# A change to a kernel

A Trainium2 kernel in raw Bass. Each change is traced through the code before it is run; then its result is given, and at the end why.

## The inputs

From the reference program:

~~~python
D_MODEL = 2048
BATCH = 1
SEQ = 256
DEPTH = 2
HEAD_DIM = 128
DN_HEADS = 6
DN_CONV = 4
DN_CHUNK = 64
POOL_WINDOWS = (2, 4, 8, 16)
POOL_GROUPS = 4
POOL_GROUP_DIM = 128
SWA_HEADS = 6
SWA_KV_HEADS = 2
SWA_WINDOW = 128
SWA_BLOCK = 128
ROPE_THETA = 10000.0
D_FF = 5632
FFN_CONV = 3
NORM_EPS = 1e-6
DN_W = DN_HEADS * HEAD_DIM
POOL_W = POOL_GROUPS * POOL_GROUP_DIM
SWA_W = SWA_HEADS * HEAD_DIM
SWA_KV_W = SWA_KV_HEADS * HEAD_DIM
MIX_W = DN_W + POOL_W + SWA_W
IN_SIZES = (3 * DN_W, DN_W, DN_HEADS, DN_HEADS, POOL_W, SWA_W, SWA_KV_W, SWA_KV_W)
IN_W = int(sum(IN_SIZES))
IN_OFFSETS = tuple(int(v) for v in np.cumsum(IN_SIZES)[:-1])
kernel_name = "hybrid_parallel_heads_deltanet_pool_swa"
_drawn_inputs = setup_inputs
def setup_inputs(seed: int = 0) -> dict:
    key = jax.random.key(seed)
    ks = jax.random.split(key, 24)
    f32 = jnp.float32
    def nrm(k, shape, scale):
        return jax.random.normal(k, shape, f32) * scale
    def gain(k, shape):
        return 1.0 + 0.02 * jax.random.normal(k, shape, f32)
    x = jax.random.normal(ks[0], (BATCH, SEQ, D_MODEL), f32)
    offs = jax.random.randint(ks[1], (BATCH, 1), 0, 1024)
    positions = (offs + jnp.arange(SEQ)[None, :]).astype(jnp.int32)
    dt = jnp.exp(jax.random.uniform(ks[2], (DEPTH, DN_HEADS), f32, math.log(1e-3), math.log(1e-1)))
    return {
        "x": x,
        "positions": positions,
        "norm_mix_pre": gain(ks[3], (DEPTH, D_MODEL)),
        "w_in": nrm(ks[4], (DEPTH, D_MODEL, IN_W), D_MODEL ** -0.5),
        "dn_conv_w": nrm(ks[5], (DEPTH, DN_CONV, 3 * DN_W), DN_CONV ** -0.5),
        "dn_a_log": jnp.log(jax.random.uniform(ks[6], (DEPTH, DN_HEADS), f32, 1.0, 16.0)),
        "dn_dt_bias": dt + jnp.log(-jnp.expm1(-dt)),
        "dn_norm_w": gain(ks[7], (DEPTH, HEAD_DIM)),
        "pool_w": nrm(ks[8], (DEPTH, POOL_GROUPS, POOL_GROUP_DIM, POOL_GROUP_DIM), POOL_GROUP_DIM ** -0.5),
        "pool_scale": gain(ks[9], (DEPTH, POOL_W)),
        "swa_sinks": nrm(ks[10], (DEPTH, SWA_HEADS), 1.0),
        "w_out": nrm(ks[11], (DEPTH, MIX_W, D_MODEL), MIX_W ** -0.5),
        "norm_mix_post": gain(ks[12], (DEPTH, D_MODEL)),
        "norm_ffn_pre": gain(ks[13], (DEPTH, D_MODEL)),
        "ffn_w_up": nrm(ks[14], (DEPTH, D_MODEL, 2 * D_FF), D_MODEL ** -0.5),
        "ffn_conv_w": nrm(ks[15], (DEPTH, FFN_CONV, 2 * D_FF), FFN_CONV ** -0.5),
        "ffn_conv_b": nrm(ks[16], (DEPTH, 2 * D_FF), 0.01),
        "ffn_w_down": nrm(ks[17], (DEPTH, D_FF, D_MODEL), D_FF ** -0.5),
        "norm_ffn_post": gain(ks[18], (DEPTH, D_MODEL)),
    }
def setup_inputs(seed=0):
    import zlib
    import numpy as np
    out = dict(_drawn_inputs(seed))
    spreads = {}
    factors = {'dn_norm_w': 3.948, 'pool_scale': 3.342, 'ffn_conv_b': 4.825, 'norm_ffn_post': 3.385}
    for name, (base, spread) in spreads.items():
        noise = np.random.default_rng([zlib.crc32(name.encode()), seed]).standard_normal(out[name].shape)
        drawn = base * np.exp(spread * noise) if base else spread * noise
        out[name] = jnp.asarray(drawn.astype(out[name].dtype))
    for name, factor in factors.items():
        out[name] = (out[name] * factor).astype(out[name].dtype)
    return out
~~~

## The kernel

This version passes the check below. Parts that the changes do not touch are left out, as marked.

~~~python
from contextlib import ExitStack
import concourse.bass as bass
import itertools
import numpy as np
from concourse import mybir
F32 = mybir.dt.float32
F32R = mybir.dt.float32r
I32 = mybir.dt.int32
ALU = mybir.AluOpType
ACT = mybir.ActivationFunctionType
AX = mybir.AxisListType
P = 128
D = 2048
T = 256
# ... lines 15 to 19 left out
DN_TILES = 3 * DN_H
DN_TAPS = 4
CH = 64
# ... lines 23 to 47 left out
HEAD = [(COL_SK, 40), (COL_SV, 42), (COL_SQ, 0), (COL_SQ + 256, 2), (COL_SQ + 512, 4)]
# ... lines 49 to 64 left out
TURNED = tuple([(a, 0), (b, 0)] + [(bank, n) for bank in rest for n in range(2)]
# ... lines 66 to 68 left out
FILL_FULL = dict(turned=8, normed=2, products=2, n_turned=1, residual=(1, 1, 1, 1, 1), step=(1, 1, 1, 1, 2), uw=2,
                 states=(0.5, 0.5, 0.5, 0.5), steps=(0.5, 0.5, 0.5), out=2.5, end=0)
FILL_LAST = dict(turned=7, normed=2, products=2, n_turned=1, residual=(1, 1, 1, 1, 1), step=(1, 1, 1, 1, 1), uw=2,
# ... lines 72 to 74 left out
R_PRE, R_FFN, R_DNC, R_PS = 0, KT, 2 * KT, 2 * KT + DN_TAPS * DN_TILES
R_DNW = R_PS + NPOOL
R_ONE = R_DNW + 1
R_FC = R_ONE
R_FB = R_FC + FFN_TAPS * 2 * FT
R_ALL = R_FB + 2 * FT
FROWS = R_ALL - R_ONE
# ... lines 82 to 91 stand in the diff
    same = (i // CH) == (j // CH)
# ... lines 93 to 99 stand in the diff
    c[:, C_SWA + P:C_SWA + 2 * P] = np.where(j > i, 0, far)
    c[:, C_SWA + 2 * P:C_SWA + 3 * P] = np.where(j <= i, 0, far)
    for g, w in enumerate(WINDOWS):
        c[:, C_COR + 16 * g:C_COR + 16 * (g + 1)] = w / np.minimum(np.arange(16) + 1, w)
    freq = (1.0 / np.float32(10000.0) ** (np.arange(0, HD, 2, dtype=np.float32) / np.float32(HD))).astype(np.float32)
    c[:, C_INVF] = np.concatenate([freq, freq])
    c[:, C_SGN] = np.where(np.arange(P) < HD // 2, 1, -1)
    return c
def trunk(nc, a, out):
    with ExitStack() as ctx:
# ... lines 110 to 112 left out
        def sem(name):
            if name not in used:
                used[name] = ctx.enter_context(nc.semaphore(name))
            return used[name]
# ... lines 117 to 128 left out
        scr = sb("scratch", [P, 18, 512])
        const = sb("const", [P, C_ALL])
# ... lines 131 to 140 left out
        vec = sb("vec", [P, 11, 4])
        soft = sb("soft", [P, 4, REP, 2])
        mhalf = sb("mhalf", [P, 16])
        inv_rms = sb("inv_rms", [P, T])
        scaled = sb("scaled", [P, 2, 2, T])
        gate_half = scaled[:, 0, 0, :]
        ps = ctx.enter_context(nc.psum_tensor("ps", [P, 8, 512], F32))
# ... lines 148 to 154 stand in the diff
        w_post = scr[:, 8:12, :]
        squares = scr[:, 12:16, :]
        y_ab = scr[:, 16:18, :].rearrange("p a (b n) -> p a b n", b=2)
        half = scr[:, 0:2, :].rearrange("p a (b n) -> p a b n", b=2)
        summed = scr[:, 2:4, :].rearrange("p a (b n) -> p a b n", b=2)
        (q_s, k_s, v_s, z_s, attn, _, _, kbeg, kdec, vb, pw, resid, u_m, e1, e2, vs, gb, eg_row) = (
            scr[:, i, :] for i in range(18))
        inv, o_m, low_m = v_s, e1, e1
# ... lines 163 to 171 stand in the diff
            return flat_scr.rearrange("p (h b n) -> p h b n", h=2, n=CH)[:, :, 0:3:2, :]
        def halves(ap):
            return ap.rearrange("p (m c n) -> p m c n", m=4, c=2)
        def state_bank(c):
            return 2 if c else 6
        rope_x, roped = scr[:, 0:2, :].rearrange("p a (b n) -> p (a b) n", n=T), scr[:, 2:4, :].rearrange("p a (b n) -> p (a b) n", n=T)
# ... lines 178 to 184 left out
        def mats(ap):
            return ap.rearrange("p (m n) -> p m n", m=4)
        def over(vec4):
            return vec4.unsqueeze(2).broadcast_to([P, 4, P])
# ... lines 189 to 196 left out
        def at(l):
            return slice(l, l + 1)
# ... lines 199 to 211 left out
        def hold(eng, s, value):
            eng.wait_ge(s, value)
            eng.sem_inc(sem("passed"), 1)
# ... lines 215 to 236 left out
        def gates_act(act, l):
# ... lines 238 to 242 left out
            act.activation(heads_all[:, l, 0, :], heads_all[:, l, 0, :], ACT.Exp)
            act.drain()
            act.activation(gtmp[:, 1], gtmp[:, 1], ACT.Ln, bias=1.0).then_inc(sem("gate_ln"), 1)
        def decays_act(act, l):
            act.wait_ge(sem("gate_sums"), l + 1)
            act.activation(gate[:, 3], gate[:, 1], ACT.Exp)
            act.activation(gate[:, 4], gtmp[:, 3], ACT.Exp)
            act.activation(gate[:, 5:7].rearrange("p v h t -> p (v h t)"), ps[:, 7, 24:48],
                           ACT.Exp).then_inc(sem("gate_exp"), 1)
        def swa_act(act, l, kv, more, last, begin):
            v = l * SWA_KV + kv + 1
            act.wait_ge(sem("v_turned"), v)
            act.activation(v_tok, ps[:, 2, 0:T], ACT.Copy).then_inc(sem("v_tok_ready"), 1)
# ... lines 256 to 258 left out
            for i in range(REP):
                for b in range(2):
                    pr = prob[:, i, 0:P] if b == 0 else prob[:, i, P:3 * P]
                    act.activation(pr, pr, ACT.Exp, bias=soft[:, 1, i, b:b + 1],
                                   accum_out=soft[:, 3, i, b:b + 1])
            act.activation(soft[:, 2], soft[:, 2], ACT.Exp).then_inc(sem("exps_done"), 1)
            more(1, 2, 3)
            act.wait_ge(sem("p_turned"), v)
            for i in range(REP):
                ins = act.activation(prob_t[:, i, :], ps[:, 5 + i, 0:3 * P], ACT.Copy)
# ... lines 269 to 274 left out
        def pool_act(act, l):
            act.wait_ge(sem("pool_mixed"), l + 1)
            for g in range(NPOOL):
                ins = act.activation(act_t[:, T_POOL + g, :], ps[:, 3 + 3 * (g // 2), (g % 2) * T:(g % 2 + 1) * T],
                                     ACT.Copy, scale=par_all[:, l, R_PS + g:R_PS + g + 1])
            ins.then_inc(sem("pool_out"), 1)
        def silu_qkv(act, l, g, ahead=0, parts=(0, 1, 2)):
            bufs = ((0, T_QKV), (1, T_QKV + DN_H), (2, T_QKV + 2 * DN_H))
            hold(act, sem("dn_tapped"), l * 9 + 3 * g + (3 * ahead + parts[-1] + 1))
# ... lines 284 to 287 left out
        def delta_act(act, l, g, more, begin, ahead, last=False):
# ... lines 289 to 291 left out
            act.activation(e2, ps[:, 3, :], ACT.Square).then_inc(sem("k_squared"), 1)
            for c in range(2):
                act.activation(halves(e1)[:, :, 1 - c, :], halves(q_s)[:, :, c, :],
                               ACT.Square).then_inc(sem("q_squared"), 1)
            act.wait_ge(sem("delta_out"), v)
            hold(act, sem("evacuated"), l * A_PAIRS + 4 * g + (P_GROUP + 4 + 2))
            act.activation(z_s, act_t[:, bass.ds(2 * g + T_Z, 2), :].rearrange("p a n -> p (a n)"),
                           ACT.Silu).then_inc(sem("dn_silued"), 1)
            act.preload_act_table_set("exp_and_others")
# ... lines 301 to 316 stand in the diff
            begin(1)
            more(11)
            act.wait_ge(sem("uw_done"), v)
            act.activation(u_m, ps[:, 5, :], ACT.Copy).then_inc(sem("u_copied"), 1)
            if not last:
                act.preload_act_table_set("silu_and_others")
            act.wait_ge(sem("attn_ready"), v)
# ... lines 324 to 328 left out
            for c in range(2):
                r = slice(CH * (1 - c), CH * (2 - c))
                act.activation(e2[r, :], ps[r, state_bank(c), :], ACT.Square).then_inc(sem("o_squared"), 1)
            for c in range(2):
                r = slice(CH * (1 - c), CH * (2 - c))
                act.activation(o_m[r, :], ps[r, state_bank(c), :], ACT.Copy).then_inc(sem("o_copied"), 1)
            more(14, 15)
        def gate_x_dve(dve, l):
            dve.drain()
            dve.tensor_tensor(gtmp[:, 0], ba[:, :, DN_H:NBA].rearrange("p t h -> p h t"),
                              heads_all[:, l, 1, :].unsqueeze(2).broadcast_to([P, DN_H, TT]), ALU.add)
            dve.drain().then_inc(sem("gate_x"), 1)
        def gates_dve(dve, l):
# ... lines 342 to 344 left out
            dve.tensor_scalar(gtmp[:, 2], gtmp[:, 2], 1.0, None, ALU.add)
            dve.drain()
            dve.tensor_tensor(gtmp[:, 0], gtmp[:, 0], gtmp[:, 1], ALU.add)
            dve.reciprocal(gate[:, 2], gtmp[:, 2])
            dve.drain()
            dve.scalar_tensor_tensor(gate[:, 0], gtmp[:, 0], -1.0,
                                     heads_all[:, l, 0, :].unsqueeze(2).broadcast_to([P, DN_H, TT]), ALU.mult, ALU.mult)
            dve.drain().then_inc(sem("gate_g_ready"), 1)
        def decays_dve(dve, l):
# ... lines 354 to 356 left out
            dve.tensor_tensor(gtmp[:, 3].rearrange("p h t -> p (h t)"), ps[:, 7, 12:24],
                              gate[:, 1].rearrange("p h t -> p (h t)"), ALU.subtract)
            dve.drain().then_inc(sem("gate_sums"), 1)
        def rope_dve(dve, l, kv):
# ... lines 361 to 363 left out
            for src, c0, n in ((q3, 0, 3), (k1, 3, 1)):
                for to, of in ((0, 64), (64, 0)):
                    dve.tensor_tensor(rope_x[to:to + 64, c0:c0 + n, :], src[of:of + 64],
                                      sin_t[of:of + 64, :].unsqueeze(1).broadcast_to([64, n, T]), ALU.mult)
                dve.tensor_tensor(roped[:, c0:c0 + n, :], src, cos_t[:].unsqueeze(1).broadcast_to([P, n, T]),
                                  ALU.mult)
            dve.drain()
            dve.tensor_tensor(roped, roped, rope_x, ALU.add).then_inc(sem("roped"), 1)
        def swa_dve(dve, l, kv, more, finish, taps):
# ... lines 373 to 381 left out
            sinks = heads_all[:, l, 2, 3 * kv:3 * kv + 3].unsqueeze(2).broadcast_to([P, REP, 2])
# ... lines 383 to 385 left out
            dve.tensor_tensor(soft[:, 2], sinks, soft[:, 0], ALU.subtract)
# ... lines 387 to 390 left out
            dve.tensor_tensor(soft[:, 3], soft[:, 3], soft[:, 2], ALU.add)
# ... lines 392 to 394 left out
            for b, sl in ((0, slice(0, P)), (1, slice(P, 3 * P))):
                n = P * (b + 1)
                dve.tensor_tensor(prob[:, :, sl], prob[:, :, sl],
                                  soft[:, 3, :, b].unsqueeze(2).broadcast_to([P, REP, n]), ALU.mult)
# ... lines 399 to 411 left out
        def delta_dve(dve, l, g, more, finish, taps, windowed=None, second=3):
# ... lines 413 to 417 left out
            G, GC, BETA, EG, KD = (gate_g[:, i, :] for i in range(5))
            dve.tensor_copy(mats(gb), over(G)).then_inc(sem("g_spread"), 1)
            dve.wait_ge(sem("k_squared"), v)
            dve.tensor_reduce(vec[:, 1, :], mats(e2), AX.X, ALU.add)
            dve.tensor_tensor(vec[:, 6, :], BETA, EG, ALU.mult)
            dve.drain()
            dve.tensor_scalar(vec[:, 1, :], vec[:, 1, :], EPS, None, ALU.add)
            dve.drain().then_inc(sem("k_ms"), 1)
            more(0)
            dve.tensor_tensor(mats(kdec), mats(ps[:, 3, :]), over(KD), ALU.mult)
            dve.wait_ge(sem("k_rs"), v)
            dve.tensor_tensor(vec[:, 2, :], vec[:, 3, :], vec[:, 3, :], ALU.mult)
            dve.tensor_tensor(vec[:, 7, :], BETA, vec[:, 3, :], ALU.mult)
            dve.drain()
            dve.tensor_tensor(vec[:, 6, :], vec[:, 6, :], vec[:, 2, :], ALU.mult)
            dve.scalar_tensor_tensor(vec[:, 10, :], BETA, -1.0, vec[:, 2, :], ALU.mult, ALU.mult)
            dve.drain()
            dve.tensor_tensor(mats(kbeg), mats(ps[:, 3, :]), over(vec[:, 6, :]), ALU.mult)
            dve.wait_ge(sem("kv_turned"), 2 * v)
            dve.tensor_tensor(mats(vb), mats(ps[:, 4, :]), over(vec[:, 7, :]), ALU.mult)
# ... lines 438 to 465 stand in the diff
                more(4 + k)
# ... lines 467 to 480 stand in the diff
            taps(1)
            dve.memset(state, 0.0)
            more(10)
            dve.wait_ge(sem("w_done"), v)
            for c in range(2):
                dve.tensor_copy(w_of[:, :, c, :], halves(ps[:, W_BANKS[c], :])[:, :, c, :])
# ... lines 487 to 489 left out
            for n in range(4):
                t, c = n // 2, n % 2
                for h in range(2):
                    m, b = 2 * h + t, c ^ h
                    r = slice(CH * b, CH * (b + 1))
                    dve.wait_ge(sem("ws_done"), 8 * v - 7 + 2 * n + h)
                    dve.tensor_tensor(v_new[r, h * P:(h + 1) * P], mats(u_m)[r, m, :],
                                      mats(ps[r, state_bank(b), :])[:, m, :],
                                      ALU.subtract).then_inc(sem("v_new_ready"), 1)
# ... lines 499 to 504 left out
                if n < 3:
                    for h in range(2):
                        dve.wait_ge(sem("state_add"), 6 * v - 5 + 2 * n + h)
                        sh = state[:, h * P:(h + 1) * P]
                        dve.scalar_tensor_tensor(sh, sh, gate_g[:, 5 + (c ^ h), 2 * h + t:2 * h + t + 1],
                                                 ps[:, 3 + 4 * h, 0:P], ALU.mult,
                                                 ALU.add).then_inc(sem("state_ready"), 1)
# ... lines 512 to 516 left out
            dve.tensor_reduce(vec[:, 8, :], mats(e2), AX.X, ALU.add)
            dve.drain()
            dve.scalar_tensor_tensor(vec[:, 8, :], vec[:, 8, :], 1.0 / HD, vec[:, 4, :], ALU.mult, ALU.add)
# ... lines 520 to 523 left out
            dve.tensor_tensor(mats(o_m), mats(o_m), over(vec[:, 9, :]), ALU.mult).then_inc(sem("o_ready"), 1)
# ... lines 525 to 535 left out
        def gates_pe(pe, l):
            pe.wait_ge(sem("gate_g_ready"), l + 1)
            gm = gate[:, 0].rearrange("p h t -> p (h t)")
            chunk0, chunk1 = (block[:, CH * c:CH * c + 1].broadcast_to([P, P]) for c in range(2))
            for i, w in enumerate((upper, block, chunk0, chunk1)):
                ins = pe.matmul(ps[:, 7, 12 * i:12 * (i + 1)], w, gm, start=True, stop=True)
            ins.then_inc(sem("gate_summed"), 1)
        def swa_pe(pe, l, kv, more):
# ... lines 544 to 546 left out
            for t in range(TT):
                ins = pe.transpose(ps[:, 2, t * P:(t + 1) * P], act_t[:, T_SV + kv, t * P:(t + 1) * P], ident)
# ... lines 549 to 555 left out
            if kv == 0:
                hold(pe, sem("gate_exp"), l + 1)
            pe.wait_ge(sem("p_ready"), v)
            for i in range(REP):
                for b in range(3):
                    ins = pe.transpose(ps[:, 5 + i, b * P:(b + 1) * P], prob[:, i, b * P:(b + 1) * P], ident)
# ... lines 562 to 565 left out
            for i in range(REP):
                bank, c = 3 + i // 2, (i % 2) * T
                pt = prob_t[:, i, :]
                pe.matmul(ps[:, bank, c:c + P], v_tok[:, 0:P], pt[:, 0:P], start=i != 1, stop=True,
                          skip_group_check=True)
                pe.matmul(ps[:, bank, c + P:c + T], v_tok[:, 0:P], pt[:, P:2 * P], start=False, stop=False,
                          skip_group_check=True)
                ins = pe.matmul(ps[:, bank, c + P:c + T], v_tok[:, P:T], pt[:, 2 * P:3 * P], start=False,
                                stop=True, skip_group_check=True)
# ... lines 575 to 583 left out
        def delta_pe(pe, l, g, more, fill, tail=None, begin=False):
            def four(bank, w, r):
                w, r = mats(w), mats(r)
                for m in range(4):
                    ins = pe.matmul(ps[:, bank, m * P:(m + 1) * P], w[:, m, :], r[:, m, :], start=True, stop=True)
                return ins
            def diagonal(bank, w, r):
# ... lines 591 to 597 stand in the diff
                for m in range(4):
                    for c in range(2):
# ... lines 600 to 610 stand in the diff
                    ins = pe.transpose(ps[:, bank, m * P:(m + 1) * P], mats(src)[:, m, :], ident)
                return ins
            v = l * NG + g + 1
            def turn_kv(v):
                for i, src in enumerate((k_s, v_s)):
                    pe.wait_ge(sem("dn_silued"), 4 * v - 2 + i)
                    turn(3 + i, src).then_inc(sem("kv_turned"), 1)
            if begin:
                turn_kv(v)
# ... lines 620 to 631 stand in the diff
            more(fill["normed"])
# ... lines 633 to 648 stand in the diff
                for c in range(2):
                    r = slice(CH * c, CH * (c + 1))
                    ins = pe.matmul(ps[r, 5, m * P:(m + 1) * P], chunk(inv, c)[:, m, :], vb[r, m * P:(m + 1) * P],
                                    start=m == 0, stop=True, skip_group_check=True)
            ins.then_inc(sem("uw_done"), 1)
            more(fill["uw"])
            for n in range(4):
                t, c = n // 2, n % 2
                def rows_of(h):
                    return slice(CH * (c ^ h), CH * ((c ^ h) + 1))
                for h in range(2):
                    m, b = 2 * h + t, c ^ h
                    pe.wait_ge(sem("state_ready"), 8 * v - 7 + 2 * n + h)
                    pe.matmul(ps[:, state_bank(b), m * P:(m + 1) * P],
                              wq[:, m, 2 * b:2 * b + 2, :].rearrange("p c n -> p (c n)"),
                              state[:, h * P:(h + 1) * P], start=True, stop=False,
                              skip_group_check=True).then_inc(sem("ws_done"), 1)
                more(fill["states"][n])
                hold(pe, sem("v_new_ready"), 8 * v - 7 + 2 * n + 1)
                if n < 3:
                    for h in range(2):
                        m = 2 * h + t
                        pe.matmul(ps[:, 3 + 4 * h, 0:P], kdec[rows_of(h), m * P:(m + 1) * P],
                                  v_new[rows_of(h), h * P:(h + 1) * P],
# ... lines 673 to 680 stand in the diff
                    ins.then_inc(sem("o_done"), 1)
                if n < 3:
                    more(fill["steps"][n])
            more(fill["out"])
            pe.wait_ge(sem("o_copied"), 2 * v)
            if tail is None:
# ... lines 687 to 690 left out
            turn(7, o_m).then_inc(sem("o_turned"), 1)
            more(fill["end"])
        def param_loads(l):
# ... lines 694 to 702 left out
            rest = [(rows2[p0:p0 + r1 - r0, l, b, :], src[l, r0:r1, :])
                    for src, r0, r1, b, p0 in ((fc, 0, 128, 0, 0), (fc, 128, 256, 1, 0),
                                               (fc, 256, 264, 2, 0), (fb, 0, 88, 2, 8))]
            rest += [(heads_all[:, l, i, :], a[name][at(l), :].broadcast_to([P, DN_H]))
# ... lines 707 to 709 left out
        def _(sp):
# ... lines 711 to 714 left out
            def first_pair(s):
                dst, src = raw_a[:, 1, 4 * s:4 * s + 4, :], w_in[0, :, 4 * s:4 * s + 4, HEAD[0][0]:HEAD[0][0] + 256]
                if s < 3:
                    sp.dma_start(dst, src).then_inc(sem(f"first_in{s}"), 16)
                else:
                    sp.dma_start(dst, src).then_inc(landed[1], 16)
# ... lines 721 to 723 left out
            def pair(l, q, j, dst, src):
                sp.wait_ge(lo_done, l * SUBS + 8 * j + (4 * q if q < 3 else 4 * q + 4))
                sp.dma_start(dst, src).then_inc(landed[slot(l, q)], 16)
# ... lines 727 to 732 left out
            def post_weights(l, name):
                sp.dma_start(w_post.rearrange("p a n -> p (a n)"),
                             a[name][at(l), :].broadcast_to([P, D])).then_inc(sem("post_w_in"), 16)
            for l in range(DEPTH):
                sp.wait_ge(sem("mixed"), l + 1)
                if l == 0:
# ... lines 739 to 741 left out
                    sp.dma_start(const[:, C_U:C_ALL], a["consts"][:, C_U:C_ALL]).then_inc(sem("const_in"), 16)
                    sp.dma_start(scr[:, 0, 0:T].bitcast(I32),
                                 a["positions"].broadcast_to([P, T])).then_inc(sem("pos_in"), 16)
# ... lines 745 to 788 left out
        def _(pool):
            pool.memset(mhalf[:], -0.5).then_inc(sem("mhalf_set"), 1)
            pool.wait_ge(sem("mhalf_set"), 1)
            def root(dst, src, n, of, value, done):
                pool.wait_ge(sem(of), value)
                pool.tensor_tensor(dst, src, mhalf[:, 0:n], ALU.pow).then_inc(sem(done), 1)
# ... lines 795 to 798 left out
            def windows(l):
                hold(pool, sem("evacuated"), l * A_PAIRS + (N_IN + 2))
                hold(pool, sem("uw_done"), NG * l + NG)
# ... lines 802 to 806 left out
                for i in range(1, NPOOL):
                    src, dst = win[i % 2], win[(i + 1) % 2]
# ... lines 809 to 828 left out
        def _(act):
# ... lines 830 to 832 left out
            def hi_part(l, q, j, s):
# ... lines 834 to 837 left out
                act.activation(w_hi[:, own(q, s), :], raw_part(l, q, s), ACT.Copy).then_inc(hi_done, 1)
# ... lines 839 to 844 left out
            def gate_hi(l):
                act.wait_ge(sem("gates_in"), 16 * l)
                act.activation(gw_hi, gw_k, ACT.Copy).then_inc(hi_done, 4)
            def pre_norm(l, f, col, blocks=range(8), sums=True):
                later = {1: (0, 0), 2: (0, 1), 3: (0, 2), 4: (0, 3), 5: (1, 0), 6: (1, 1)}
                for b in blocks:
                    for k in (2 * b, 2 * b + 1):
                        if k < 2 or k % 2 == 0:
                            act.wait_ge(sem("h_turned"), turned_count(l, f, k))
                        act.activation(h_hi[:, k, :], turned(f, k), ACT.Copy,
                                       scale=par_all[:, l, col + k:col + k + 1]).then_inc(sem("h_hi_done"), 1)
# ... lines 856 to 860 left out
            def post_norm(l, f, hi_next):
                q_last = P_DOWN + N_DOWN - 1 if f else P_OUT + N_OUT - 1
                def square(t, c):
# ... lines 864 to 869 left out
                    bank = bank_of(f, t, c)
# ... lines 871 to 882 left out
            def x_hi(l, q, j, k, subs=None):
                act.wait_ge(sub_used, l * SUBS + 8 * j + (4 * q if subs is None else subs + 4))
                act.activation(h_hi[:, 2 * (q % 2):2 * (q % 2) + 2, :], act_t[:, bass.ds(k, 2), :],
                               ACT.Copy).then_inc(sem("x_hi_done"), 1)
            def out_x_hi(l, xp):
                act.activation(h_hi[:, 2 * xp:2 * xp + 2, :], act_t[:, OUT_TILES[xp]:OUT_TILES[xp] + 2, :],
                               ACT.Copy).then_inc(sem("x_hi_done"), 1)
# ... lines 890 to 894 left out
            act.dma_start(const[:, 0:C_U], a["consts"][:, 0:C_U]).then_inc(sem("ident_in"), 16)
# ... lines 896 to 898 left out
            for l in range(DEPTH):
                if l == 0:
                    for s in range(4):
# ... lines 902 to 905 left out
                        act.activation(w_hi[:, own(1, s), :], raw[:, 1, s * 1024:(s + 1) * 1024],
                                       ACT.Copy).then_inc(hi_done, 1)
# ... lines 908 to 911 left out
                    act.activation(gw_hi, gw_k, ACT.Copy).then_inc(sem("first_gw_hi"), 1)
# ... lines 913 to 917 left out
                for q in range(2, P_GROUP + 1):
                    hi(l, q)
                    if q == 2:
                        act.wait_ge(sub_used, sub_count(l, 0))
                        act.activation(gate_half[0:N2, :], ps[0:N2, GATE_BANK, T:2 * T],
                                       ACT.Copy).then_inc(sem("gate_half"), 1)
                    if l == 0 and q == 3:
                        act.wait_ge(sem("angle_ready"), 1)
                        act.activation(sin_t[:], scr[:, 1, 0:T], ACT.Sin).then_inc(sem("sined"), 1)
                        act.activation(cos_t[:], scr[:, 1, 0:T], ACT.Sin, scale=0.5).then_inc(sem("sined"), 1)
# ... lines 928 to 936 left out
                def conv_begin(q, tile, count):
                    act.wait_ge(sem("conv_scaled"), l * 9 + count)
                    for i in range(2):
                        ins = act.activation(act_t[:, bass.ds(tile + (T_QKV + i), 1), :].rearrange("p a n -> p (a n)"),
                                             scaled[:, q % 2, i, :], ACT.Copy,
                                             scale=par_all[:, l, bass.ds(tile + (R_DNC + 3 * DN_TILES + i), 1)])
# ... lines 943 to 980 left out
                def ffn_half(l, j, ab):
                    act.wait_ge(sub_used, sub_count(l, P_UP + ab, j))
                    act.activation(half[:, ab], up_pair(ab, T), ACT.Copy).then_inc(sem("half_out"), 1)
# ... lines 984 to 1011 left out
        def _(dve):
# ... lines 1013 to 1015 left out
            def lo_part(l, q, j, s):
                dve.wait_ge(hi_done, l * SUBS + 8 * j + (4 * q + s + 1))
                dve.tensor_tensor(w_lo[:, own(q, s), :], raw_part(l, q, s),
                                  w_hi[:, own(q, s), :].bitcast(F32), ALU.subtract).then_inc(lo_done, 1)
            def mean(kind, l, f, t, ssq, ms):
# ... lines 1021 to 1023 left out
                dve.tensor_scalar(small[:, ms + t:ms + t + 1], small[:, ssq + 16 + t:ssq + 17 + t], 1.0 / D, EPS,
                                  ALU.mult, ALU.add).then_inc(sem(kind + "_ms"), 1)
# ... lines 1026 to 1028 left out
            def gate_lo(l):
                dve.wait_ge(hi_done, l * SUBS + 4)
                dve.tensor_tensor(gw_lo, gw_k, gw_hi.bitcast(F32), ALU.subtract).then_inc(lo_done, 4)
            def h_low(l, f, col, b):
                for k in (2 * b, 2 * b + 1):
                    dve.wait_ge(sem("h_hi_done"), 32 * l + (16 * f + (k if b == 0 else 2 * b + 1) + 1))
                    dve.scalar_tensor_tensor(h_lo[:, k, :], turned(f, k), par_all[:, l, col + k:col + k + 1],
                                             h_hi[:, k, :].bitcast(F32), ALU.mult,
                                             ALU.subtract).then_inc(sem("h_lo_done"), 1)
# ... lines 1038 to 1048 left out
            def update_first(l, f):
                dve.wait_ge(sem("post_rs"), 4 * l + (2 * f + 2))
                for i, name in enumerate(("x_first", "x_new1")):
                    xc = x[:, 1, 256 * i:256 * (i + 1)]
                    dve.scalar_tensor_tensor(xc, h_tok[:, 1, 256 * i:256 * (i + 1)], small[:, 45:46], xc,
                                             ALU.mult, ALU.add).then_inc(sem(name), 1)
            def update(l, f, t, c):
# ... lines 1056 to 1058 left out
                dve.scalar_tensor_tensor(xc, h_tok[:, t, c * 512:(c + 1) * 512], small[:, 44 + t:45 + t], xc,
                                         ALU.mult, ALU.add).then_inc(sem(f"x_new{t}"), 1)
            def norm_in(l, f, lo_next, late=lambda t, c: None):
# ... lines 1062 to 1072 left out
                if l == 0 and f == 0:
                    dve.wait_ge(sem("first_gw_hi"), 1)
                    dve.tensor_tensor(gw_lo, gw_k, gw_hi.bitcast(F32), ALU.subtract).then_inc(sem("first_gw_lo"), 1)
                pre_mean(l, f, 0)
                pre_mean(l, f, 1)
            def norm_out(l, f, lo_next):
# ... lines 1079 to 1094 left out
                dve.scalar_tensor_tensor(small[:, 41:42], small[:, 7:8], 1.0 / D, small[:, 21:22], ALU.mult,
                                         ALU.add).then_inc(sem("post_ms"), 1)
# ... lines 1097 to 1118 left out
            def x_lo(l, q, j, k, f, m):
                dve.wait_ge(sem("x_hi_done"), l * (N_OUT + N_DOWN) + f * N_OUT + 2 * j + (m + 1))
                sl = slice(2 * (q % 2), 2 * (q % 2) + 2)
                dve.tensor_tensor(h_lo[:, sl, :], act_t[:, bass.ds(k, 2), :], h_hi[:, sl, :].bitcast(F32),
                                  ALU.subtract).then_inc(sem("x_lo_done"), 1)
            def out_x_lo(l, xp):
                dve.wait_ge(sem("x_hi_done"), l * (N_OUT + N_DOWN) + xp + 1)
                sl = slice(2 * xp, 2 * xp + 2)
                dve.tensor_tensor(h_lo[:, sl, :], act_t[:, OUT_TILES[xp]:OUT_TILES[xp] + 2, :], h_hi[:, sl, :].bitcast(F32),
                                  ALU.subtract).then_inc(sem("x_lo_done"), 1)
# ... lines 1129 to 1169 left out
            for l in range(DEPTH):
# ... lines 1171 to 1173 left out
                def rows(q):
# ... lines 1175 to 1219 left out
                def conv_scale(q, j):
                    dve.wait_ge(sub_used, sub_count(l, q, j))
                    dve.tensor_tensor(scaled[:, q % 2], rows(q), inv_pair, ALU.mult).then_inc(sem("evacuated"), 1)
# ... lines 1223 to 1247 left out
                hold(dve, sem("gate_exp"), l + 1)
# ... lines 1249 to 1276 left out
                for u in range(9, 4 * N_OUT):
                    q, p, _, _ = out_sub(u)
                    lo_part(l, q, 0, p)
                    if u == 9:
                        hold(dve, sem("pool_out"), l + 1)
# ... lines 1282 to 1287 left out
                def taps(l, j, ab):
                    dve.wait_ge(sem("half_out"), l * N_UP + 2 * j + (ab + 1))
                    dve.tensor_tensor(summed[:, ab], up_pair(ab, 0), half[:, ab],
                                      ALU.add).then_inc(sem("evacuated"), 1)
# ... lines 1292 to 1333 left out
        def _(pe):
# ... lines 1335 to 1347 left out
            def up_high(q, s, kk, i):
                k, c = 4 * s + kk, 256 * kk + 128 * i
                pe.matmul(ps[:, up_bank(q - P_UP, i), :], w_hi[:, own(q, s), c:c + P],
                          h_both[:, k, :, :].rearrange("p a n -> p (a n)"), start=k == 0, stop=False,
                          skip_group_check=True)
# ... lines 1353 to 1381 left out
            def h_ready(l, f, k):
                hold(pe, sem("h_lo_done"), 32 * l + (16 * f + k + 1))
            def turn(l, f, c):
                for t in range(TT):
                    turn_half(l, f, c, t)
# ... lines 1387 to 1402 left out
            def turn_two(l, f):
# ... lines 1404 to 1406 left out
                else:
                    pe.wait_ge(sem("first_par"), 16 * N_FIRST)
                    pe.transpose(ps[:, 4, 0:R_ONE], rows1[0:R_ONE, 0, :],
                                 ident[0:R_ONE, 0:R_ONE]).then_inc(sem("params_turned"), 1)
# ... lines 1411 to 1440 left out
            def spread_rms(l, f):
                pe.wait_ge(sem("pre_rs"), 4 * l + (2 * f + 2))
                for t in range(TT):
                    ins = pe.matmul(ps[:, RMS_BANK, t * P:(t + 1) * P], small[:, 52 + t:53 + t].broadcast_to([P, P]),
                                    ident, start=True, stop=True)
# ... lines 1446 to 1463 left out
            def pair_b(l, q, j, m, f, first):
                pe.wait_ge(sem("x_lo_done"), l * (N_OUT + N_DOWN) + f * N_OUT + 2 * j + (m + 1))
                for s in range(4):
                    if first and f == 1 and s == 2:
                        hold(pe, sem("evacuated"), l * A_PAIRS + (N_IN + N_UP + 2))
# ... lines 1469 to 1477 left out
            def out_tile(l, u, t, k, c, at_c):
                _, s, kind, xp = out_sub(u)
                tok, cols = slice(t * P, (t + 1) * P), slice(512 * at_c, 512 * (at_c + 1))
# ... lines 1481 to 1492 left out
            def out_rest(l):
                hold(pe, sem("pool_out"), l + 1)
                for u in range(N_SOON, 4 * N_OUT - 4):
# ... lines 1496 to 1503 left out
                    for t in range(TT):
                        for c in range(2):
                            if u == N_SOON and t == 1 and c == 1:
                                hold(pe, sem("delta_out"), l * NG + NG + 1)
# ... lines 1508 to 1548 left out
            pe.wait_ge(sem("mhalf_set"), 1)
# ... lines 1550 to 1623 left out
~~~

## The check

Each version is built for the chip and then run in the instruction-level simulator with its race detector on. The run must end, and the outputs must be finite and agree with the reference within bounds. A version can fail by a data race, a semaphore race, a deadlock, NaN or inf, wrong values, a read of memory that it has not written, or a refusal by the build. The simulator fills memory that was never written with NaN and refuses most reads of bytes that still belong to an earlier tile.

## Change 1, to the kernel above

~~~diff
--- before.py
+++ after.py
@@ -82,10 +82,12 @@
 C_ID, C_TWO = 0, P
 C_U, C_LS, C_BD = P + NBA, 2 * P + NBA, 3 * P + NBA
 C_SWA = 4 * P + NBA
+C_UP = C_LS + CH
 C_COR = C_SWA + 3 * P
 C_INVF = C_COR + NPOOL * 16
 C_SGN = C_INVF + 1
-C_ALL = C_SGN + 1
+C_IDP = C_SGN + 1
+C_ALL = C_IDP + CH
 def constants():
     c = np.zeros((P, C_ALL), np.float32)
     i, j = np.arange(P)[:, None], np.arange(P)[None, :]
@@ -93,7 +95,10 @@
     c[:, C_ID:C_ID + P] = i == j
     c[:, C_TWO:C_U] = (i % NBA == np.arange(NBA)) & (i < N2)
     c[:, C_U:C_U + P] = same & (i <= j)
-    c[:, C_LS:C_LS + P] = same & (i > j)
+    r, n = i % CH, j[:, 0:CH]
+    c[:, C_LS:C_LS + CH] = r > n
+    c[:, C_UP:C_UP + CH] = r <= n
+    c[:, C_IDP:C_IDP + CH] = r == n
     c[:, C_BD:C_BD + P] = same
     far = np.float32(-1e30)
     c[:, C_SWA:C_SWA + P] = np.where(j <= i, 0, far)
@@ -148,7 +153,7 @@
         ident = const[:, C_ID:C_ID + P]
         two_rows = const[:, C_TWO:C_U]
         upper = const[:, C_U:C_U + P]
-        lower = const[:, C_LS:C_LS + P]
+        lower_p, upper_p, ident_p = (const[:, c0:c0 + CH] for c0 in (C_LS, C_UP, C_IDP))
         block = const[:, C_BD:C_BD + P]
         inv_pair = inv_rms[:].unsqueeze(1).broadcast_to([P, 2, T])
         h_tok = scr[:, 0:8, :].rearrange("p a (b n) -> p (a b n)", b=1).rearrange("p (t d) -> p t d", t=TT)
@@ -163,9 +168,13 @@
         v_new, state = vs[:, 0:256], vs[:, 256:512]
         wq = scr[:, 5:7, :].rearrange("p a (m n) -> p (a m) n", m=2).rearrange("p m (c n) -> p m c n", c=4)
         w_of, qd_of = wq[:, :, 0:4:3, :], wq[:, :, 1:3, :]
-        RESID_BANKS, STEP_BANKS, W_BANKS = (3, 2), (6, 5), (7, 6)
+        RESID_BANK, STEP_BANK, W_BANKS = 3, 6, (7, 2)
+        def packed(ap):
+            return ap[:, 0:4 * CH].rearrange("p (m n) -> p m n", m=4)
         def chunk(ap, c):
-            return mats(ap)[CH * c:CH * (c + 1), :, CH * c:CH * (c + 1)]
+            return packed(ap)[CH * c:CH * (c + 1)]
+        def four_times(mask):
+            return mask.unsqueeze(1).broadcast_to([P, 4, CH])
         def places(i, c):
             n = (5 - 2 * c) * CH
             flat_scr = scr[:, :, :].rearrange("p a n -> p (a n)")[:, i * 512 + CH * c:i * 512 + CH * c + 2 * n]
@@ -301,16 +310,14 @@
             more(0, 1)
             more(2)
             act.wait_ge(sem("decay_arg"), v)
-            act.activation(e1, e1, ACT.Exp, scale=-1.0)
-            act.activation(e2, e2, ACT.Exp).then_inc(sem("decayed"), 1)
+            act.activation(packed(e1), packed(e1), ACT.Exp, scale=-1.0)
+            act.activation(packed(e2), packed(e2), ACT.Exp).then_inc(sem("decayed"), 1)
             act.activation(eg_row, ps[:, 2, :], ACT.Exp).then_inc(sem("eg_spread"), 1)
             more(3, 4)
             more(5)
             for k in range(5):
                 act.wait_ge(sem("residual"), 5 * v - 4 + k)
-                for c in range(2):
-                    act.activation(chunk(resid, c), chunk(ps[:, RESID_BANKS[c], :], c),
-                                   ACT.Copy).then_inc(sem("resid_copied"), 1)
+                act.activation(packed(resid), packed(ps[:, RESID_BANK, :]), ACT.Copy).then_inc(sem("resid_copied"), 1)
                 if k == 0:
                     begin(0)
                 more(6 + k)
@@ -438,28 +445,31 @@
             dve.drain().then_inc(sem("scaled"), 1)
             more(1)
             dve.wait_ge(sem("gc_rows"), v)
-            dve.tensor_tensor(mats(gb), mats(ps[:, 2, :]), over(GC), ALU.subtract)
-            dve.drain()
-            dve.tensor_scalar(e1, gb, 0.0, None, ALU.max)
-            dve.tensor_scalar(e2, gb, 0.0, None, ALU.min)
+            for c in range(2):
+                rows = slice(CH * c, CH * (c + 1))
+                dve.tensor_tensor(chunk(gb, c), halves(ps[:, 2, :])[rows, :, c, :],
+                                  GC[rows].unsqueeze(2).broadcast_to([CH, 4, CH]), ALU.subtract)
+            dve.drain()
+            dve.tensor_scalar(packed(e1), packed(gb), 0.0, None, ALU.max)
+            dve.tensor_scalar(packed(e2), packed(gb), 0.0, None, ALU.min)
             dve.drain().then_inc(sem("decay_arg"), 1)
             dve.tensor_scalar(vec[:, 4, :], ps[:, 5, 0:4], -2.0 * EPS * HD, EPS * EPS * HD, ALU.mult, ALU.add)
             more(2)
             dve.wait_ge(sem("decayed"), v)
             for m in range(4):
-                em = mats(e1)[:, m, :]
-                dve.scalar_tensor_tensor(em, em, vec[:, 10, m:m + 1], lower, ALU.mult, ALU.mult)
+                em = packed(e1)[:, m, :]
+                dve.scalar_tensor_tensor(em, em, vec[:, 10, m:m + 1], lower_p, ALU.mult, ALU.mult)
             dve.drain()
             dve.wait_ge(sem("kk_done"), v)
-            dve.tensor_tensor(pw, ps[:, 6, :], e1, ALU.mult).then_inc(sem("n_ready"), 1)
-            dve.drain()
-            dve.tensor_tensor(mats(low_m), ident.unsqueeze(1).broadcast_to([P, 4, P]), mats(pw), ALU.subtract)
+            dve.tensor_tensor(packed(pw), packed(ps[:, 6, :]), packed(e1), ALU.mult).then_inc(sem("n_ready"), 1)
+            dve.drain()
+            dve.tensor_tensor(packed(low_m), four_times(ident_p), packed(pw), ALU.subtract)
             dve.wait_ge(sem("n_turned"), v)
-            dve.tensor_tensor(mats(inv), mats(ps[:, 5, :]), ident.unsqueeze(1).broadcast_to([P, 4, P]),
-                              ALU.add).then_inc(sem("inv_ready"), 2)
+            dve.tensor_tensor(packed(inv), packed(ps[:, 5, :]), four_times(ident_p),
+                              ALU.add).then_inc(sem("inv_ready"), 1)
             more(3)
             finish(0)
-            dve.tensor_tensor(mats(e2), mats(e2), upper.unsqueeze(1).broadcast_to([P, 4, P]), ALU.mult)
+            dve.tensor_tensor(packed(e2), packed(e2), four_times(upper_p), ALU.mult)
             dve.wait_ge(sem("eg_spread"), v)
             dve.tensor_tensor(qd_of, halves(q_s), halves(eg_row), ALU.mult)
             for k in range(5):
@@ -467,14 +477,13 @@
                 if 1 <= k < DN_TAPS:
                     taps(0, (k,))
                 dve.wait_ge(sem("inv_product"), 5 * v - 4 + k)
-                for c in range(2):
-                    dve.scalar_tensor_tensor(chunk(inv, c), chunk(inv, c), 2.0, chunk(ps[:, STEP_BANKS[c], :], c),
-                                             ALU.mult, ALU.subtract).then_inc(sem("inv_ready"), 1)
+                dve.scalar_tensor_tensor(packed(inv), packed(inv), 2.0, packed(ps[:, STEP_BANK, :]), ALU.mult,
+                                         ALU.subtract).then_inc(sem("inv_ready"), 1)
                 dve.drain()
                 if k == 0:
                     dve.drain()
                     dve.wait_ge(sem("qk_done"), v)
-                    dve.tensor_tensor(attn, ps[:, 7, :], e2, ALU.mult).then_inc(sem("attn_ready"), 1)
+                    dve.tensor_tensor(packed(attn), packed(ps[:, 7, :]), packed(e2), ALU.mult).then_inc(sem("attn_ready"), 1)
                 if k == second:
                     finish(1)
             more(9)
@@ -591,7 +600,7 @@
                 for m in range(4):
                     for c in range(2):
                         cols = slice(m * P + CH * c, m * P + CH * (c + 1))
-                        ins = pe.matmul(ps[CH * c:CH * (c + 1), bank, cols], w[:, cols], r[:, cols], start=m == 0,
+                        ins = pe.matmul(chunk(ps[:, bank, :], c)[:, m, :], w[:, cols], r[:, cols], start=m == 0,
                                         stop=True, skip_group_check=True)
                 return ins
             def by_chunk(banks, w, r):
@@ -600,11 +609,17 @@
                         ins = pe.matmul(halves(ps[:, banks[c], :])[:, m, c, :], mats(w)[CH * c:CH * (c + 1), m, :],
                                         chunk(r, c)[:, m, :], start=m == 0, stop=True, skip_group_check=True)
                 return ins
-            def chunks(banks, w, r):
+            def chunks(bank, w, r):
                 for m in range(4):
                     for c in range(2):
-                        ins = pe.matmul(chunk(ps[:, banks[c], :], c)[:, m, :], chunk(w, c)[:, m, :], chunk(r, c)[:, m, :],
+                        ins = pe.matmul(chunk(ps[:, bank, :], c)[:, m, :], chunk(w, c)[:, m, :], chunk(r, c)[:, m, :],
                                         start=m == 0, stop=True, skip_group_check=True)
+                return ins
+            def turn_chunks(bank, src):
+                for m in range(4):
+                    for c in range(2):
+                        ins = pe.matmul(chunk(ps[:, bank, :], c)[:, m, :], chunk(src, c)[:, m, :],
+                                        ident_p[CH * c:CH * (c + 1)], start=m == 0, stop=True, skip_group_check=True)
                 return ins
             def turn(bank, src):
                 for m in range(4):
@@ -620,12 +635,14 @@
                 return
             more(fill["turned"])
             pe.wait_ge(sem("q_squared"), 2 * v)
-            for m in range(4):
-                pe.matmul(ps[:, 5, m:m + 1], mats(e1)[:, m, :], mhalf[:, 0:1], start=True, stop=True)
             pe.wait_ge(sem("g_spread"), v)
             for m in range(4):
                 ins = pe.matmul(ps[:, 2, m * P:(m + 1) * P], mats(gb)[:, m, :], upper, start=True, stop=True)
             ins.then_inc(sem("gc_rows"), 1)
+            for m in range(4):
+                for c in range(2):
+                    pe.matmul(ps[CH * c:CH * (c + 1), 5, m:m + 1], halves(e1)[:, m, c, :], mhalf[:, 0:1],
+                              start=m == 0, stop=True, skip_group_check=True)
             diagonal(6, k_s, k_s).then_inc(sem("kk_done"), 1)
             pe.wait_ge(sem("delta_out"), v)
             diagonal(7, k_s, q_s).then_inc(sem("qk_done"), 1)
@@ -633,16 +650,16 @@
             more(fill["products"])
             pe.wait_ge(sem("n_ready"), v)
             pe.wait_ge(sem("eg_spread"), v)
-            turn(5, pw).then_inc(sem("n_turned"), 1)
+            turn_chunks(5, pw).then_inc(sem("n_turned"), 1)
             more(fill["n_turned"])
             for k in range(5):
-                hold(pe, sem("inv_ready"), 12 * v - 10 + 2 * k)
-                chunks(RESID_BANKS, inv, low_m).then_inc(sem("residual"), 1)
+                hold(pe, sem("inv_ready"), 6 * v - 5 + k)
+                chunks(RESID_BANK, inv, low_m).then_inc(sem("residual"), 1)
                 more(fill["residual"][k])
-                hold(pe, sem("resid_copied"), 10 * v - 8 + 2 * k)
-                chunks(STEP_BANKS, resid, inv).then_inc(sem("inv_product"), 1)
+                hold(pe, sem("resid_copied"), 5 * v - 4 + k)
+                chunks(STEP_BANK, resid, inv).then_inc(sem("inv_product"), 1)
                 more(fill["step"][k])
-            pe.wait_ge(sem("inv_ready"), 12 * v)
+            pe.wait_ge(sem("inv_ready"), 6 * v)
             pe.wait_ge(sem("attn_ready"), v)
             by_chunk(W_BANKS, kbeg, inv).then_inc(sem("w_done"), 1)
             for m in range(4):
@@ -673,8 +690,7 @@
                                   start=True, stop=True).then_inc(sem("state_add"), 1)
                 for h in range(2):
                     m, b = 2 * h + t, c ^ h
-                    cols = slice(m * P + CH * b, m * P + CH * (b + 1))
-                    ins = pe.matmul(ps[rows_of(1 - h), state_bank(b), m * P:(m + 1) * P], attn[rows_of(h), cols],
+                    ins = pe.matmul(ps[rows_of(1 - h), state_bank(b), m * P:(m + 1) * P], packed(attn)[rows_of(h), m, :],
                                     v_new[rows_of(h), h * P:(h + 1) * P], start=False, stop=True,
                                     skip_group_check=True)
                 if n == 3:
~~~

### Trace

1. Hunks in order.
   - Constants: `C_UP = C_LS + CH`, `C_IDP = C_SGN + 1`, `C_ALL` grows by 64 columns; 64-wide masks.
   - Views: `lower_p`, `upper_p`, `ident_p` replace `lower`.
   - Layout: `RESID_BANK` 3, `STEP_BANK` 6, `W_BANKS` (7, 2); `packed`, a new `chunk`, `four_times`.
   - ACT: exps on packed `e1`/`e2`; one residual copy, one `resid_copied` increment per k.
   - DVE: packed `gb`, `e1`, `e2`, `pw`, `low_m`, `inv`, `attn`; `inv_ready` goes up 1 + 5 times.
   - PE helpers: `diagonal` and `chunks` write packed banks; `turn_chunks` is added.
   - PE body: the bank-5 matmuls on `e1` move behind the `gc_rows` increment and are split by c; new counts.
   - PE steps: the `attn` operand becomes `packed(attn)[rows_of(h), m, :]`.

2. Are the new constants right and loaded? `C_LS..C_LS+63` holds r > n and `C_LS+64..C_LS+127` holds r <= n, filling the old 128-column `lower`. `C_IDP` starts after the single `C_SGN` column. With r = i % 64, partition 64+5 carries row 5 of chunk 1, which is the in-chunk form of the old masks. `sp.dma_start(const[:, C_U:C_ALL], ...)` brings the new columns in with the rest, and `const` is sized by `C_ALL`. The extra 256 bytes per partition is small. Nothing is wrong here.

3. Does `packed`/`chunk` address the same values? For c=1, m=2, `chunk` gives partitions 64..127 and columns 128..191. `diagonal` writes there the product of channel columns 2*128+64 .. 2*128+127, K=128, M=64, N=64. The last trip m=3 ends at column 255. `packed(attn)[rows_of(h), m, :]` picks partitions of chunk b = c^h, formerly columns m*P+CH*b. At n=3, h=0: t=1, c=1, b=1, m=1, so partitions 64..127 and columns 64..127: the same block. Values agree.

4. PSUM start flags: two groups now share a bank. `start=m == 0` fires once for c=0 (partitions 0..63) and once for c=1 (64..127). The Trainium skill's PSUM page clears written bits per bank and per 32-partition quadrant written, so c=1's start leaves quadrants 0 and 1 alone. For m=1..3 the bits of the new columns are clear and the write overwrites. The result is sound.

5. Can the two row tiles of `chunks` collide in one bank? c=0 uses input partitions 0..63 and output partitions 0..63; c=1 uses 64..127 for both. The same page reports the measured row-tile error for one bank × quadrant; these outputs lie in different quadrants. `by_chunk` writes all 128 output partitions from both row tiles, and it still has separate banks 7 and 2. No shared quadrant appears.

6. Counts of `inv_ready`. Layer 0, first group, v=1: the initial add makes 1, and the k=0..4 updates make 2..6. PE holds at 6v-5+k = 1, 2, 3, 4, 5 and then waits for 6. v=2: holds 7..11, final 12. A middle trip, k=2, needs 3, reached by the k=1 update. `resid_copied`: 5v-4+k = 1..5, one increment each. Any other users would lie in lines left out.

7. Reuse of banks 3 and 6 in the loop. `residual` k+1 writes bank 3 only after `inv_ready` for k+1, which follows `inv_product` k, which follows `resid_copied` k. The DVE read of bank 6 carries the `inv_ready` increment, and the next step product comes later. The first write of bank 6 after `kk_done` follows `n_ready`, carried by the DVE read of it. These chains close.

8. W in bank 2. The gc rows there are read by the DVE subtract and by ACT's `eg_row` exp; PE passes `pe.wait_ge(sem("eg_spread"), v)` and many `inv_ready` values before `by_chunk`. State products for b=1 rewrite bank 2 after `state_ready` 8v-6. The first `state_ready` increments are in left-out lines behind the two `w_of` copies, so that edge cannot be read in full; the printed copies both precede them.

9. New operands. `turn_chunks` uses `ident_p[CH * c:CH * (c + 1)]`, K=64 on the same partitions as its source: matched. The DVE subtract takes one PSUM input and one SBUF scalar view, both starting at partition 64c. That is legal under the one-PSUM-input rule.

10. Next the moved matmuls. Old PE order: wait `q_squared`, four matmuls reading `mats(e1)[:, m, :]` into `ps[:, 5, m:m+1]`, then the gc matmuls with `ins.then_inc(sem("gc_rows"), 1)`. As matmuls complete in program order, `gc_rows` >= v then covered the `e1` reads and the bank-5 writes. New order: gc matmuls, `gc_rows` increment, then eight matmuls reading `halves(e1)[:, m, c, :]` and writing `ps[CH * c:CH * (c + 1), 5, m:m+1]`. Does anything else tell DVE that they are done?

11. DVE side, v=1: `dve.wait_ge(sem("gc_rows"), v)`, two subtracts into `gb`, `dve.drain()`, then `dve.tensor_scalar(packed(e1), packed(gb), 0.0, None, ALU.max)`. That overwrites `e1` columns 0..255 on all partitions. The PE reads for m=0 and m=1 cover exactly columns 0..255. No wait stands between `gc_rows` and this write; the drain is DVE's own and says nothing about PE. The read and the write are unordered.

12. The result has the same gap. After `decay_arg` DVE runs `dve.tensor_scalar(vec[:, 4, :], ps[:, 5, 0:4], ...)`. The first later PE signal that would cover the writes is `kk_done`, from `diagonal(6, ...)`, and DVE waits for it only after the `decayed` wait and the `em` loop. ACT's `decayed` depends on `decay_arg`, not on PE's bank-5 work. So a PE write and a DVE read of bank 5, same quadrants, are also unordered, and `more(2)` comes after the read. The hunk prints these stretches whole, so no hidden wait can lie within them.

13. Could the race be met after another failure? The build sees no illegal shape in the printed code, and the semaphore counts progress. Wrong norms or NaN would only be consequences of the same missing edge.

14. Weighing: packing, masks, counts and banks hold. The move of the `e1` matmuls past `gc_rows` removes the only edge protecting `e1` from DVE's overwrite and bank 5 from DVE's early read. The missing order exists on every schedule, from the first delta group, so a race detector should report it first. The forecast is a data race on `e1` or on PSUM bank 5.

Verdict before the run: it fails with a data race (chance of passing: 4 in 100).

### Result

The version failed with a data race.

~~~text
RaceCondition: Single-core race (core 0)
WRITE(scratch) without proper synchronization with prior op READ(scratch) which is PE instruction #1113, but this WRITE is only synchronized with PE instructions through #1112.
Prior Instruction I-6508 :  PE Matmult out=[dt.float32@ps_set+2560:[[4096, 64], [1, 1]]] in=[dt.float32@mhalf_set:[[16, 128], [1, 1]], dt.float32@scratch_set+6656:[[9216, 128], [1, 64]]] start_tensor_calc=True stop_tensor_calc=True tile_size=(128, 64) tile_position=(0, 0) 
Current Instruction I-2633 : DVE TensorScalarPtr out=[dt.float32@scratch_set+6656:[[9216, 128], [1, 256]]] in=[dt.float32@scratch_set+8192:[[9216, 128], [1, 256]], 0] op0=AluOpType.max reverse0=False op1=AluOpType.bypass reverse1=False apply_transpose=False is_tensor_scalar_addr=False is_scalar_tensor_tensor=False is_tensor_tensor_scan=False negate_second_output=False 
~~~

## Trying a fix

Steps 10 to 12 found this. PE #1113, the first moved matmul, reads `e1` (scratch+6656) for bank 5 (ps+2560); DVE's `max` overwrites it, synchronized only through #1112, the last gc matmul. The `gc_rows` increment must follow all eight moved matmuls, covering both gaps.

~~~diff
--- before.py
+++ after.py
@@ -639,9 +639,9 @@
             for m in range(4):
                 ins = pe.matmul(ps[:, 2, m * P:(m + 1) * P], mats(gb)[:, m, :], upper, start=True, stop=True)
-            ins.then_inc(sem("gc_rows"), 1)
             for m in range(4):
                 for c in range(2):
-                    pe.matmul(ps[CH * c:CH * (c + 1), 5, m:m + 1], halves(e1)[:, m, c, :], mhalf[:, 0:1],
-                              start=m == 0, stop=True, skip_group_check=True)
+                    ins = pe.matmul(ps[CH * c:CH * (c + 1), 5, m:m + 1], halves(e1)[:, m, c, :], mhalf[:, 0:1],
+                                    start=m == 0, stop=True, skip_group_check=True)
+            ins.then_inc(sem("gc_rows"), 1)
             diagonal(6, k_s, k_s).then_inc(sem("kk_done"), 1)
             pe.wait_ge(sem("delta_out"), v)
~~~

PE matmuls complete in program order, so the increment on the last moved matmul covers the gc products, every read of `e1` and every write of bank 5 before DVE passes `gc_rows`. The count stays one per group, and the moved matmuls wait for nothing that DVE produces after `gc_rows`, so no cycle arises. The remaining risk is a second fault hidden by the first, likely around bank 2 or the packed banks in left-out lines. Chance of passing: 85 in 100.

The patched version passed the check.

The pass confirms that the increment on the last moved matmul supplies the missing edge and that no second fault which the check finds was hidden; the patched version was not run on a chip. The patch cures the fault and keeps the packing. It gives up the overlap of the eight matmuls with DVE's two subtracts, which need from PE only the gc matmuls on bank 2. Putting the loop back before the bank-2 matmuls would also serve.

## Why change 1 failed

The deciding rule is that a wait covers only work up to the instruction that carries the increment. It comes from the message, and the code bears it out. In the passing kernel the `e1` matmuls stood before that instruction, and matmuls complete in program order (the Trainium skill's TensorE page).

A chip is exposed too: nothing makes DVE wait for those reads, or for bank 5's writes before it reads `ps[:, 5, 0:4]`. The Trainium skill's PSUM page makes an overlap in time on one bank and quadrant an error. The subtracts probably leave PE time, so damage would depend on timing.

The trace in hindsight. The forecast before the first run was right; steps 10 and 11 decided it, and they hold. One wording in step 3 is false, without effect on the verdict: the columns of `k_s` that `diagonal` slices are token columns, and the channels lie on the 128 partitions that the product sums over.

The recounts hold: `inv_ready` holds 1..5 then 6, and 7..11 then 12; `resid_copied` 1..5; `state_ready` 8v-6 for b=1.

Step 12's second gap is real in the printed order but was not reported. The patched version closes it with the same moved increment. Step 8 rested partly on left-out lines for the first `state_ready` increments. The pass of the patched version, which leaves the lines of steps 2 to 9 as change 1 made them, supports those steps in the simulator only.

To carry over. When matmuls are moved past the instruction that carries a semaphore increment, list every buffer they read and every bank they write, and check that each waiter on that semaphore, and whatever is ordered only through that waiter, still has another edge before it overwrites what they read or touches, in the same quadrants, a bank that they write.
